# A change to a kernel

A Trainium2 kernel in raw Bass. Each change is traced through the code before it is run; then its result is given, and at the end why.

## The inputs

From the reference program:

~~~python
D_MODEL = 2048
BATCH = 1
SEQ = 256
DEPTH = 2
D_MIX = D_MODEL
D_POOL = D_MIX // 2
POOL_WINDOWS = (2, 4, 8, 16)
N_POOL_GROUPS = len(POOL_WINDOWS)
POOL_C = D_POOL // N_POOL_GROUPS
N_HEADS = 8
NOPE_DIM = 128
ROPE_DIM = 64
V_DIM = 128
D_ATT = N_HEADS * V_DIM
Q_LORA = D_MODEL // 4
KV_LORA = D_MODEL // 4
ROPE_THETA = 10000.0
Q_BLOCK = 128
D_IN = D_POOL + Q_LORA + KV_LORA + ROPE_DIM
D_FF = 5632
CONV_W = 3
PLE_DIM = 256
EPS = 1e-6
kernel_name = 'hybrid_pool_mla_convffn_ple'
_drawn_inputs = setup_inputs
def setup_inputs(seed: int = 0) -> dict:
    key = jax.random.key(seed)
    ks = jax.random.split(key, 24)
    f32 = jnp.float32
    def nrm(k, shape, fan_in):
        return jax.random.normal(k, shape, f32) * (fan_in ** -0.5)
    def gain(k, shape):
        return 1.0 + 0.02 * jax.random.normal(k, shape, f32)
    return {
        'x': jax.random.normal(ks[0], (BATCH, SEQ, D_MODEL), f32),
        'p': jax.random.normal(ks[1], (DEPTH, BATCH, SEQ, PLE_DIM), f32),
        'positions': jnp.broadcast_to(jnp.arange(SEQ, dtype=jnp.int32), (BATCH, SEQ)),
        'norm_mix_g': gain(ks[2], (DEPTH, D_MODEL)),
        'w_in': nrm(ks[3], (DEPTH, D_MODEL, D_IN), D_MODEL),
        'pool_w': nrm(ks[4], (DEPTH, N_POOL_GROUPS, POOL_C, POOL_C), POOL_C),
        'pool_scale': gain(ks[5], (DEPTH, D_POOL)),
        'q_norm_g': gain(ks[6], (DEPTH, Q_LORA)),
        'w_uq': nrm(ks[7], (DEPTH, Q_LORA, N_HEADS * (NOPE_DIM + ROPE_DIM)), Q_LORA),
        'kv_norm_g': gain(ks[8], (DEPTH, KV_LORA)),
        'w_ukv': nrm(ks[9], (DEPTH, KV_LORA, N_HEADS * (NOPE_DIM + V_DIM)), KV_LORA),
        'w_out': nrm(ks[10], (DEPTH, D_MIX, D_MODEL), D_MIX),
        'norm_ffn_g': gain(ks[11], (DEPTH, D_MODEL)),
        'w_up': nrm(ks[12], (DEPTH, D_MODEL, 2 * D_FF), D_MODEL),
        'conv_w': nrm(ks[13], (DEPTH, CONV_W, D_FF), CONV_W),
        'conv_b': 0.01 * jax.random.normal(ks[14], (DEPTH, D_FF), f32),
        'w_down': nrm(ks[15], (DEPTH, D_FF, D_MODEL), D_FF),
        'norm_ple_g': gain(ks[16], (DEPTH, D_MODEL)),
        'w_ple': nrm(ks[17], (DEPTH, PLE_DIM, D_MODEL), PLE_DIM),
        'w_ple_gate': nrm(ks[18], (DEPTH, D_MODEL, D_MODEL), D_MODEL),
        'final_norm_g': gain(ks[19], (D_MODEL,)),
    }
def setup_inputs(seed=0):
    import zlib
    import numpy as np
    out = dict(_drawn_inputs(seed))
    spreads = {}
    factors = {'norm_mix_g': 3.844,
     'pool_scale': 3.944,
     'q_norm_g': 8.0,
     'kv_norm_g': 8.0,
     'norm_ffn_g': 3.499,
     'conv_b': 8.0,
     'norm_ple_g': 8.0,
     'final_norm_g': 2.917}
    for name, (base, spread) in spreads.items():
        noise = np.random.default_rng([zlib.crc32(name.encode()), seed]).standard_normal(out[name].shape)
        drawn = base * np.exp(spread * noise) if base else spread * noise
        out[name] = __import__('jax').numpy.asarray(drawn.astype(out[name].dtype))
    for name, factor in factors.items():
        out[name] = (out[name] * factor).astype(out[name].dtype)
    return out
~~~

## The kernel

This version passes the check below. Parts that the changes do not touch are left out, as marked.

~~~python
from contextlib import ExitStack
import numpy as np
import concourse.bass as bass
from concourse import mybir
P = 128
F32 = mybir.dt.float32
F32R = mybir.dt.float32r
I32 = mybir.dt.int32
ACT = mybir.ActivationFunctionType
ALU = mybir.AluOpType
POOL_WINDOWS = (2, 4, 8, 16)
HEADS, NOPE, ROPE, VDIM = 8, 128, 64, 128
# ... lines 13 to 90 left out
def build(nc, x, p, positions, norm_mix_g, w_in, pool_w, pool_scale, q_norm_g, w_uq, kv_norm_g, w_ukv,
          w_out, norm_ffn_g, w_up, conv_w, conv_b, w_down, norm_ple_g, w_ple, w_ple_gate, final_norm_g, out):
    L, D, _ = w_in.shape
# ... lines 94 to 100 left out
    N_BLK, UNITS, KT = plan["n_blk"], plan["units"], plan["kt"]
    CH, BL, JB = plan["chunk"], plan["block"], plan["job"]
    CHUNKS, BLOCKS, JOBS = plan["chunks"], plan["blocks"], plan["jobs"]
    LKT = LORA // P
    PKT = D_POOL // P
# ... lines 106 to 112 left out
    SCALE = float(NOPE + ROPE) ** -0.5
# ... lines 114 to 132 left out
    POOL_S = 3 * KT
    FKT = D_FF // P
    TAP = [POOL_S + PKT + t * FKT for t in range(3)]
    BIAS = TAP[2] + FKT
    G_Q = BIAS + FKT
# ... lines 138 to 140 left out
    with ExitStack() as ctx:
        def sb(name, shape, dt=F32, scope=ctx):
            return scope.enter_context(nc.sbuf_tensor(name, shape, dt))
        def sem(name):
            return ctx.enter_context(nc.semaphore(name))
# ... lines 146 to 181 left out
        prm = prm_all[:, L, :]
# ... lines 183 to 217 left out
        with ExitStack() as scope:
            gate_f = sb("gate_f", [P, 4, S], scope=scope)
            up_f = sb("up_f", [P, 4, S], scope=scope)
            conv = sb("conv", [P, 4, S], scope=scope)
# ... lines 222 to 243 left out
        w_used = sem("w_used")
        pair_ready = sem("pair_ready")
        acc_free = [sem(f"acc_free{i}") for i in range(2)]
        t_ready = sem("t_ready")
        t_done = sem("t_done")
        x_landed = [sem(f"x_landed{i}") for i in range(N_BLK)]
        mix_landed = sem("mix_landed")
        rows_landed = sem("rows_landed")
        conv_landed = sem("conv_landed")
        lat_landed = sem("lat_landed")
        pos_landed = sem("pos_landed")
        p_landed = sem("p_landed")
        fin_landed = sem("fin_landed")
        stored = sem("stored")
        pool_setup = sem("pool_setup")
        dve_setup = sem("dve_setup")
        act_setup = sem("act_setup")
        prm_t = sem("prm_t")
        prm_ready = sem("prm_ready")
        h_ready = sem("h_ready")
        sq_done = sem("sq_done")
        sq_lat_done = sem("sq_lat_done")
        rstd_step = sem("rstd_step")
        rstd_done = sem("rstd_done")
        lat_norm = sem("lat_norm")
        hT_hi = sem("hT_hi")
        lat_hi = sem("lat_hi")
        kr_out = sem("kr_out")
        kr_step = sem("kr_step")
        kr_hi = sem("kr_hi")
        u_lo = sem("u_lo")
        win_step = sem("win_step")
        diff_done = sem("diff_done")
        diff_hi = sem("diff_hi")
        diff_lo = sem("diff_lo")
        qr_step = sem("qr_step")
        qr_hi = sem("qr_hi")
        qk_hi = sem("qk_hi")
        v_hi = sem("v_hi")
        ypool_hi = sem("ypool_hi")
        s_ready = sem("s_ready")
        e_done = sem("e_done")
        p_rec = sem("p_rec")
        p_norm = sem("p_norm")
        s_sum = sem("s_sum")
        pt_hi = sem("pt_hi")
        y_hi = sem("y_hi")
        rows_wide = sem("rows_wide")
        rows_done = sem("rows_done")
        gate_step = sem("gate_step")
        up_done = sem("up_done")
        gate_lo = sem("gate_lo")
        up_lo = sem("up_lo")
        conv_step = sem("conv_step")
        silu_done = sem("silu_done")
        conv_done = sem("conv_done")
        g_done = sem("g_done")
        g_hi = sem("g_hi")
        g_lo = sem("g_lo")
        p_hi = sem("p_hi")
        ple_step = sem("ple_step")
        fin_done = sem("fin_done")
        fin_gained = sem("fin_gained")
        fin_wide = sem("fin_wide")
        fin_step = sem("fin_step")
        fin_last = sem("fin_last")
        first_rows = sem("first_rows")
        h_part = sem("h_part")
        corners_zero = sem("corners_zero")
        corner_folded = sem("corner_folded")
        h_kept = sem("h_kept")
        s_step = sem("s_step")
        s_split_hi = sem("s_split_hi")
        s_split_lo = sem("s_split_lo")
        t_made = sem("t_made")
        staged = sem("staged")
        added = sem("added")
        stage_free = sem("stage_free")
        stage_seen = sem("stage_seen")
        sums = ((corner_b[:, 0], corner_b[:, 1], corner_b[:, 2], corner_b[:, 3]),
                (corner_3[:, 0], corner_3[:, 1], corner_3[:, 2], corner_4[:, :]))
        LAT_Q, LAT_KV = 0, LKT
        DIFF = 2 * LKT
        Q_T, K_T = 0, HEADS
        HJ = KT // 2
        SQ = N_BLK - 1
        STEPS = 4 + 2 + 2 + 4 + 5
        WIN_STEPS = 1 + 2 * (2 + 1) + sum(w.bit_length() for w in POOL_WINDOWS)
        def half_of(m):
            return m % HALF_SLOTS
        def span(m):
            i = m // 2 - CH["ckr"]
            n = LATE[i % len(LATE)] // 2 * LW if 0 <= i < 2 * len(LATE) else HALF
            return (m % 2) * n, n
        def block_ready(eng, l, b):
            eng.wait_ge(w_used, l * HALVES + (HALF_SLOTS + LAST[b] + 1))
        def halves_used(eng, l, m, w=None):
            base = l * HALVES if w is None else l * HALVES + w * UNIT_HALVES
            eng.wait_ge(w_used, base + (HALF_SLOTS + m + 1))
        def chunk_of(m):
            return m // 2 if m < M_DOWN else (m - EXTRA) // 2
        B11, B21, B22, T1, T3, T2, T4 = range(CORNERS)
        X_AT = (0, 1, 2, 3, 5, 8, 11, 14)
        FORM_AT = (4, 6, 7, 9, 10, 12, 13)
        X_APART, FORM_APART = tuple(range(8)), tuple(range(8, PHASE))
        T_ORDER = (T1, T3, T2, T4)
        FORM_IN = {B11: (0, 0), B21: (0, 1), B22: (1, 1), T1: (0, 0), T3: (1, 0), T2: (1, 1), T4: (0, 1)}
        Q_MIXED, X_MIXED = (3, 4), (0, 1, 2, 5)
# ... lines 352 to 374 left out
        def scalar_of(col):
            return prm[:, col:col + 1]
# ... lines 377 to 382 left out
        def _(sp):
# ... lines 384 to 414 left out
            def rows(w, l, k0, nk, cols, n):
                view = w.rearrange("l (k p) n -> l p k n", p=P)
                return view[bass.ds(l, 1), :, bass.ds(k0, nk), bass.ds(cols, n)].rearrange("l p k n -> p (l k) n")
            def square(w, l, k4, col):
                return rows(w, l, 4 * k4, 4, col, BLK), CHUNK, BLK
            def heads_cols(w, l, width, k0, nk, c0, n):
                view = w.rearrange("l (p k) (h c) -> l p (k h) c", k=LKT, c=width)
                return view[bass.ds(l, 1), :, HEADS * k0:HEADS * (k0 + nk), c0:c0 + n].rearrange(
                    "l p k n -> p (l k) n")
            for l in range(L):
# ... lines 425 to 452 left out
                load(l, c, (pool_w[bass.ds(l, 1)].rearrange("l g (k p) n -> p (l g k) n", p=P), CHUNK, 2 * P))
# ... lines 454 to 515 left out
        def _(pool):
# ... lines 517 to 548 left out
            def factor(done, src, dst, n_terms, step0, halved=False):
                k = 0
                pool.wait_ge(rstd_done, done + 1)
                if src.shape[-1] == N_BLK and len(src.shape) == 3:
                    pool.tensor_tensor(part[:, :, :], src[:, :, 0:2], src[:, :, 2:4], ALU.add).then_inc(rstd_step, 1)
                    pool.wait_ge(rstd_step, step0 + 1)
                    pool.tensor_tensor(mean[:, :], part[:, :, 0], part[:, :, 1], ALU.add).then_inc(rstd_step, 1)
                    pool.wait_ge(rstd_step, step0 + 2)
                    k, src = 2, mean[:, :]
                pool.tensor_tensor(mean[:, :], src, consts[:, n_terms, :], ALU.mult).then_inc(rstd_step, 1)
                pool.wait_ge(rstd_step, step0 + k + 1)
                pool.tensor_tensor(mean[:, :], mean[:, :], consts[:, C_EPS, :], ALU.add).then_inc(rstd_step, 1)
                pool.wait_ge(rstd_step, step0 + k + 2)
                ins = pool.tensor_tensor(dst[:, :], mean[:, :], consts[:, C_POWER, :], ALU.pow)
                if halved:
                    ins.then_inc(rstd_step, 1)
                    pool.wait_ge(rstd_step, step0 + k + 3)
                    ins = pool.tensor_tensor(dst[:, :], dst[:, :], consts[:, C_HALF, :], ALU.mult)
# ... lines 567 to 570 left out
            for l in range(L):
# ... lines 572 to 580 left out
                pool.dma_start(p_tok[:, :, :], p_v[bass.ds(l, 1)].rearrange("l p t n -> p (l t) n")).then_inc(
# ... lines 582 to 586 left out
                def products_added(v, second):
                    p1, p7, p6, p5 = sums[second]
                    j = 2 * second
                    for k, dst in ((B11, p1), (B21, h[:, 0, j * BLK:(j + 1) * BLK]),
# ... lines 591 to 594 left out
                        pool.dma_start(dst, stage[:, k, :], accum_op=ALU.add).then_inc(added, 16)
# ... lines 596 to 608 left out
            for j in range(N_BLK - 1):
                pool.wait_ge(h_ready, 3 * N_BLK * L + 1 + j)
                cols = slice(j * BLK, (j + 1) * BLK)
                pool.tensor_tensor(h_g[:, :, cols], h[:, :, cols],
                                   fin_g[:, cols].unsqueeze(1).broadcast_to([P, TT, BLK]), ALU.mult).then_inc(
# ... lines 614 to 617 left out
            for dst, a, b, op in ((part[:, :, 0], sumsq[:, :, 0], sumsq[:, :, 1], ALU.add),
                                  (part[:, :, 1], part[:, :, 0], sumsq[:, :, 2], ALU.add),
                                  (part[:, :, 0], part[:, :, 1], consts[:, C_D, :], ALU.mult),
                                  (part[:, :, 1], part[:, :, 0], consts[:, C_EPS, :], ALU.add)):
# ... lines 622 to 629 left out
        def _(act):
# ... lines 631 to 646 left out
            def steps(l, a, b):
                for m in range(a, b):
                    if l * HALVES + m + AHEAD < L * HALVES:
                        split(l, m + AHEAD)
            act.sem_inc(sq_done, TT)
            def gained(l, job, dst, kt, gain, done):
                act.wait_ge(t_ready, turned(l, job))
                for i in range(2):
                    ins = copy(dst[0][:, kt + i, :], tps[:, job % T_BANKS, i * S:(i + 1) * S], ACT.Copy,
                               scale=scalar_of(gain + i))
# ... lines 657 to 687 left out
            def last_tanh(l, t):
# ... lines 689 to 694 left out
                copy(sg[:, 1, t, :], acc[b % 2][:, t, :], ACT.Tanh, scale=rstd["ple"][:, t:t + 1]).then_inc(
# ... lines 696 to 698 left out
            for l in range(L):
# ... lines 700 to 724 left out
                def latent(i):
                    b = BL["cq"] + 2 * i
                    block_ready(act, l, b)
                    if i == 0:
                        act.wait_ge(rstd_done, 5 * l + 2)
                        for t in range(TT):
                            copy(lat[:, i, t, :], acc[b % 2][:, t, :], ACT.Copy,
                                 scale=rstd["mix"][:, t:t + 1]).then_inc(acc_free[b % 2], 1)
                    else:
                        for t in range(TT):
                            copy(kr_in[:, t, :], acc[b % 2][:, t, KVR:LW], ACT.Copy,
                                 scale=rstd["mix"][:, t:t + 1]).then_inc(kr_out, 1)
                        for t in range(TT):
                            copy(lat[:, i, t, LW:LORA], acc[b % 2][:, t, 0:KVR], ACT.Copy,
                                 scale=rstd["mix"][:, t:t + 1]).then_inc(acc_free[b % 2], 1)
# ... lines 740 to 754 left out
                for t in range(TT):
                    copy(lat[:, 1, t, 0:LW], acc[b % 2][:, t, 0:LW], ACT.Copy,
                         scale=rstd["mix"][:, t:t + 1]).then_inc(acc_free[b % 2], 1)
# ... lines 758 to 826 left out
                def pool_rows(n):
                    b = BL["poolw"] + n
                    block_ready(act, l, b)
                    for k in range(4):
                        kt = 4 * n + k
                        copy(xb[0][:, kt, :], acc[b % 2][:, k // 2, (k % 2) * S:(k % 2 + 1) * S], ACT.Copy,
                             scale=scalar_of(POOL_S + kt)).then_inc(ypool_hi, 1)
                for i in range(HEADS + 2):
# ... lines 835 to 840 left out
                        copy(xb[0][:, PKT + i - 2, :], tps[:, JY[i - 2] % T_BANKS, 0:S], ACT.Copy).then_inc(y_hi, 1)
                    if 1 <= i <= HEADS:
                        act.wait_ge(t_ready, turned(l, JT[i - 1]))
                        copy(pt[0][:, :], tps[:, JT[i - 1] % T_BANKS, 0:3 * P], ACT.Copy).then_inc(pt_hi, 1)
                    if i < HEADS:
                        act.wait_ge(s_ready, HEADS * l + i + 1)
                        copy(prob[:, i % 2, 0:P], prob[:, i % 2, 0:P], ACT.Exp, bias=nmx[:, i % 2, 0:1],
                             scale=SCALE, accum_out=psums[:, i % 2, 0:1])
                        copy(prob[:, i % 2, P:3 * P], prob[:, i % 2, P:3 * P], ACT.Exp, bias=nmx[:, i % 2, 1:2],
                             scale=SCALE, accum_out=psums[:, i % 2, 1:2]).then_inc(e_done, 1)
                    if i == 1:
                        pool_rows(1)
                        steps(l, 50, 51)
                    elif 1 < i <= HEADS:
                        steps(l, 49 + i, 50 + i)
                def norm_job(job0, i, dst, gain):
                    gained(l, job0 + i, dst, 2 * i, gain + 2 * i, hT_hi)
                def out_job(j):
                    for i in (2 * j, 2 * j + 1):
                        norm_job(JB["ffn_norm"], i, xa, G_FFN)
                steps(l, 59, 66)
                squares(l, 0, 1)
                out_job(0)
                steps(l, 66, 70)
                squares(l, 1, 2)
                out_job(1)
                steps(l, 70, 78)
                squares(l, 2, 3)
                out_job(2)
                steps(l, 78, 86)
                squares(l, 3, 4)
                out_job(3)
                def split_u(v, n, apart):
                    at, half = raw_half(n, apart)
                    c = CH["ffn"] + 2 * (KT // 4) + at
                    m = M_UNIT + n
                    act.wait_ge(raw_landed[c % RAW_SLOTS], l * (CHUNKS // RAW_SLOTS * 16)
                                + v * (UNIT_CHUNKS // RAW_SLOTS * 16) + (c // RAW_SLOTS * 16 + 16))
                    if form_of(n, apart) in T_ORDER:
                        act.wait_ge(t_made, made(l, v, n // PHASE, T_ORDER.index(form_of(n, apart)) + 1))
                    act.wait_ge(w_used, l * HALVES + v * UNIT_HALVES + (m + 1))
                    copy(w_hi[:, half_of(m), :], raw[:, c % RAW_SLOTS, half * HALF:(half + 1) * HALF],
                         ACT.Copy).then_inc(hi_done, 1)
                def gate_low(used):
                    for k in range(2):
                        used()
                        copy(gate_f[:, 2 * k:2 * k + 2, :], acc[k][:, :, S:2 * S], ACT.Copy).then_inc(gate_lo, 1)
                def silu(u):
                    act.wait_ge(conv_done, UNITS * l + u + 1)
                    copy(gate_f[:, :, :], conv[:, :, :], ACT.Silu).then_inc(silu_done, 1)
                def up_low(u, used):
# ... lines 892 to 902 stand in the diff
                    def go(a, b):
                        for n in range(a, b):
                            split_u(v, n + AHEAD, apart)
                    def take(second, k, bank, scale=None):
                        n = PHASE * second + (FORM_APART if apart and second else FORM_AT)[k]
                        halves_used(act, l, M_UNIT + n, v)
                        if k == B11:
                            act.wait_ge(stage_free, phases(l, v, second))
                        if scale is not None:
                            copy(stage[:, k, :], bank, ACT.Copy, scale=rstd["ffn"][:, scale:scale + 1]).then_inc(staged, 1)
                            return
                        copy(stage[:, k, :], bank, ACT.Copy).then_inc(staged, 1)
                    go(0, 2)
                    up_low(u - 1, lambda: halves_used(act, l, M_UNIT - 1, v))
                    go(2, 3)
                    act.wait_ge(g_done, UNITS * l + u)
                    copy(gt[0][:, :, :], conv[:, :, :], ACT.Copy).then_inc(g_hi, 1)
                    go(3, 5)
                    act.wait_ge(s_step, 4 * (UNITS - 1) * l + 4 * v + 4)
                    copy(s_hi[:, :, :, :].rearrange("p c k s -> p (c k s)"), up_f[:, :, :].rearrange("p a s -> p (a s)"),
                         ACT.Copy).then_inc(s_split_hi, 1)
                    go(5, 7)
                    take(0, B11, tps[:, 0, :])
                    go(7, 9)
                    take(0, B21, tps[:, 1, :], 0)
                    go(9, 10)
                    take(0, B22, tps[:, 2, :], 0)
                    go(10, 12)
                    take(0, T1, tps[:, 3, :])
                    go(12, 13)
                    take(0, T3, tps[:, 0, :])
                    go(13, 15)
                    take(0, T2, tps[:, 1, :])
# ... lines 936 to 942 stand in the diff
                        take(1, B11, acc[0][:, 0, :])
                        go(22, 24)
                        take(1, B21, acc[0][:, 1, :], 0)
                        go(24, 25)
                        take(1, B22, acc[1][:, 0, :], 0)
                        go(25, 27)
                        take(1, T1, acc[1][:, 1, :])
                        go(27, 28)
                        take(1, T3, acc[0][:, 0, :])
                        go(28, 30)
                        take(1, T2, acc[0][:, 1, :])
                        take(1, T4, acc[1][:, 0, :], 1)
                        return
                    go(21, 25)
                    up_low(u, lambda: halves_used(act, l, M_UNIT + PHASE + 7, v))
                    go(25, 26)
                    take(1, B11, acc[0][:, 0, :])
                    go(26, 27)
                    take(1, B21, acc[0][:, 1, :], 0)
                    act.wait_ge(g_done, UNITS * l + UNITS)
                    copy(xa[0][:, 0:4, :], conv[:, :, :], ACT.Copy).then_inc(g_hi, 1)
                    go(27, 28)
                    take(1, B22, acc[1][:, 0, :], 0)
                    go(28, 29)
                    take(1, T1, acc[1][:, 1, :])
                    go(29, 30)
                    take(1, T3, tps[:, 0, :])
                    take(1, T2, tps[:, 1, :])
                    take(1, T4, tps[:, 2, :], 1)
                first_unit()
                with act.Fori(1, UNITS - 1) as u:
                    unit(u, u - 1, False)
                unit(UNITS - 1, UNITS - 2, True)
                d0 = M_DOWN
                def ple_job(j):
                    for i in (2 * j, 2 * j + 1):
                        norm_job(JB["ple_norm"], i, xb, G_PLE)
                steps(l, d0, d0 + 1)
                act.wait_ge(t_ready, turned(l, JB["p"]))
                copy(ppt[0][:, :, :].rearrange("p a b -> p (a b)"), tps[:, JB["p"] % T_BANKS, :], ACT.Copy).then_inc(
                    p_hi, 1)
                steps(l, d0 + 1, d0 + 3)
                e0 = d0 + 2 * N_BLK
                def pw_out(i):
                    for k in range(2):
                        b = BL["ple"] + 4 * i + k
                        if k == 0:
                            act.wait_ge(pair_ready, 5 * l + 4 + i)
                        else:
                            block_ready(act, l, b)
                        for t in range(TT):
                            copy(pw[:, i, t, k * BLK:(k + 1) * BLK], acc[b % 2][:, t, :], ACT.Copy).then_inc(
                                acc_free[b % 2], 1)
                def gate_tanh(j):
# ... lines 997 to 1003 left out
                    for t in range(TT):
                        if j == N_BLK - 1:
                            last_tanh(l, t)
                        else:
                            copy(sg[:, j % 2, t, :], acc[b % 2][:, t, :], ACT.Tanh,
                                 scale=rstd["ple"][:, t:t + 1]).then_inc(acc_free[b % 2], 1)
# ... lines 1010 to 1042 left out
            def scale_rows(t):
                act.wait_ge(rstd_done, 5 * L + 2 + t)
                act.wait_ge(fin_gained, 2)
                copy(h_g[:, t, 0:2 * BLK], h_g[:, t, 0:2 * BLK], ACT.Copy, scale=rstd["final"][:, t:t + 1]).then_inc(
# ... lines 1047 to 1059 left out
        def _(dve):
# ... lines 1061 to 1076 left out
            dve.tensor_copy(prm[:, 0:KT], acc[1][:, 0, 0:KT]).then_inc(prm_ready, 1)
# ... lines 1078 to 1086 left out
            def steps(l, a, b):
                for m in range(a, b):
                    if l * HALVES + m + AHEAD < L * HALVES:
                        split(l, m + AHEAD)
            def lo(dst, src, hi, gain=None):
                if gain is None:
                    return dve.tensor_tensor(dst, src, hi.bitcast(F32), ALU.subtract)
                return dve.scalar_tensor_tensor(dst, src, gain, hi.bitcast(F32), ALU.mult, ALU.subtract)
# ... lines 1095 to 1110 left out
            def angles():
# ... lines 1112 to 1115 left out
                for t in range(TT):
                    step(dve.tensor_scalar(ang[:, t, :], inv_freq[:, :], pos_f[:, t:t + 1], None, ALU.mult))
                after()
                for i in range(2):
                    step(dve.tensor_scalar(turns[:, i], ang[:, :, :], float(1.0 / (2.0 * np.pi)), 0.25 * i, ALU.mult,
                                           ALU.add))
                after()
                magic = 1.5 * 2.0 ** 23
                step(dve.tensor_scalar(turns[:, :], turns[:, :], magic, None, ALU.add))
# ... lines 1125 to 1130 left out
                for i in range(2):
                    step(dve.scalar_tensor_tensor(red[:, i], turns[:, i], -parts[0], ang[:, :, :], ALU.mult, ALU.add))
                after()
                for c in parts[1:]:
                    step(dve.scalar_tensor_tensor(red[:, :], turns[:, :], -c, red[:, :], ALU.mult, ALU.add))
                    after()
                step(dve.tensor_scalar(red[:, 1], red[:, 1], float(np.pi / 2), None, ALU.add))
# ... lines 1138 to 1140 left out
            def all_gains():
# ... lines 1142 to 1147 left out
                dve.tensor_copy(prm[:, KT:N_PRM], prm_all[:, 0, KT:N_PRM]).then_inc(prm_ready, 1)
            for l in range(L):
# ... lines 1150 to 1165 left out
                def latent(i):
                    dve.wait_ge(rstd_done, 5 * l + 3 + i)
                    for t in range(TT):
                        ins = dve.tensor_scalar(lat[:, i, t, :], lat[:, i, t, :],
                                                rstd[("q", "kv")[i]][:, t:t + 1], None, ALU.mult)
# ... lines 1171 to 1185 left out
                dve.tensor_tensor(o1, x1, cos[:, :, :], ALU.mult)
                dve.tensor_tensor(kr_tmp[:, 0], x2, sin[:, :, :], ALU.mult)
                dve.tensor_tensor(o2, x2, cos[:, :, :], ALU.mult)
                dve.tensor_tensor(kr_tmp[:, 1], x1, sin[:, :, :], ALU.mult).then_inc(kr_step, 1)
                dve.wait_ge(kr_step, 3 * l + 1)
                dve.tensor_tensor(o1, o1, kr_tmp[:, 0], ALU.subtract)
                dve.tensor_tensor(o2, o2, kr_tmp[:, 1], ALU.add).then_inc(kr_step, 1)
                dve.wait_ge(kr_step, 3 * l + 2)
                dve.wait_ge(rstd_done, 5 * l + 2)
                for t in range(TT):
                    dve.tensor_scalar(u_pool[1][:, t, PAD:PAD + P], ident[:, :], 0.0, rstd["mix"][:, t:t + 1], ALU.mult,
                                      ALU.add)
# ... lines 1198 to 1215 left out
                def pooled(i):
# ... lines 1217 to 1220 left out
                    for k in range(2):
# ... lines 1222 to 1228 left out
                        win_next(dve.tensor_tensor(u[:, tiles, :], bank, u[:, tiles, :], ALU.add))
# ... lines 1230 to 1234 left out
                def by_mix_row(i):
                    u = u_pool[i][:, :, PAD:PAD + S]
                    win_ready()
                    win_next(dve.tensor_tensor(u, u, mix_row[:, :].unsqueeze(1).broadcast_to([P, 4, S]), ALU.mult))
                def windows(i, k):
# ... lines 1240 to 1244 left out
                    while shift < w:
                        to = win[:, flip]
                        win_ready()
                        win_next(dve.tensor_tensor(to[:, :, PAD:PAD + S], src[:, :, PAD:PAD + S],
                                                   src[:, :, PAD - shift:PAD + S - shift], ALU.add))
# ... lines 1250 to 1252 left out
                    win_next(dve.scalar_tensor_tensor(first, first, float(w),
                                                      inv_cnt[:, 0:w].unsqueeze(1).broadcast_to([P, 2, w]), ALU.mult,
                                                      ALU.mult))
                    win_ready()
                    dve.scalar_tensor_tensor(u[:, :, PAD:PAD + S], src[:, :, PAD:PAD + S], 1.0 / w,
                                             u[:, :, PAD:PAD + S], ALU.mult, ALU.subtract).then_inc(diff_done, 1)
# ... lines 1259 to 1277 left out
                for t in range(TT):
# ... lines 1279 to 1284 left out
                    dve.tensor_tensor(o1, q1, ct, ALU.mult)
                    dve.tensor_tensor(tmp[0], q2, st, ALU.mult).then_inc(qr_step, 1)
                    dve.tensor_tensor(o2, q2, ct, ALU.mult)
                    dve.tensor_tensor(tmp[1], q1, st, ALU.mult).then_inc(acc_free[b % 2], 1)
# ... lines 1289 to 1291 left out
                    dve.tensor_tensor(o2, o2, tmp[1], ALU.add).then_inc(qr_step, 1)
# ... lines 1293 to 1342 left out
                for i in range(HEADS + 2):
                    k = i % 2
                    if i < HEADS:
# ... lines 1346 to 1348 left out
                        dve.tensor_tensor(prob[:, k, 0:P], bank[:, P:2 * P], mask[:, P:2 * P], ALU.add).then_inc(
                            s_sum, 1)
                        dve.tensor_tensor_reduce(prob[:, k, P:3 * P], bank[:, 2 * P:4 * P], mask[:, :], 1.0, MASKED,
                                                 ALU.add, ALU.max, mx[:, k, 1:2])
                        dve.wait_ge(s_sum, HEADS * l + i + 1)
                        dve.tensor_tensor_reduce(prob[:, k, 0:P], bank[:, 0:P], prob[:, k, 0:P], 1.0, MASKED,
                                                 ALU.add, ALU.max, mx[:, k, 0:1]).then_inc(t_done, 1)
                        dve.wait_ge(t_done, JOBS * l + JS[i] + 1 + T_BANKS)
                        dve.tensor_scalar(nmx[:, k, :], mx[:, k, :], -SCALE, None, ALU.mult).then_inc(s_ready, 1)
# ... lines 1358 to 1369 left out
                    if i < HEADS:
# ... lines 1371 to 1373 left out
                        dve.tensor_scalar(prob[:, k, 0:P], prob[:, k, 0:P], prec[:, k, 0:1], None, ALU.mult)
                        dve.tensor_scalar(prob[:, k, P:3 * P], prob[:, k, P:3 * P], prec[:, k, 1:2], None,
                                          ALU.mult).then_inc(p_norm, 1)
# ... lines 1377 to 1383 left out
                def add_block(l, b, j, kept=None):
                    block_ready(dve, l, b)
                    for t in range(TT):
                        hb = h[:, t, j * BLK:(j + 1) * BLK]
                        if b < BL["ffn"]:
                            ins = dve.tensor_tensor(hb, acc[b % 2][:, t, :], hb, ALU.add)
# ... lines 1390 to 1401 left out
                def by_token(dst, src, t):
                    return dve.scalar_tensor_tensor(dst, src, rstd["ffn"][:, t:t + 1], dst, ALU.mult, ALU.add)
# ... lines 1404 to 1410 left out
                steps(l, 66, 68)
                add_block(l, BL["out"] + 1, 1)
                steps(l, 68, 70)
                out_job(1)
                steps(l, 70, 76)
                add_block(l, BL["out"] + 2, 2)
                steps(l, 76, 78)
                out_job(2)
                steps(l, 78, 84)
                add_block(l, BL["out"] + 3, 3)
                steps(l, 84, 86)
                out_job(3)
                def split_u(v, n, apart):
                    at, half = raw_half(n, apart)
                    slot = (CH["ffn"] + 2 * (KT // 4) + at) % RAW_SLOTS
                    m = M_UNIT + n
                    dve.wait_ge(hi_done, l * HALVES + v * UNIT_HALVES + (m + 1))
                    dve.wait_ge(w_used, l * HALVES + v * UNIT_HALVES + (m + 1))
                    dve.tensor_tensor(w_lo[:, half_of(m), :], raw[:, slot, half * HALF:(half + 1) * HALF],
                                      w_hi[:, half_of(m), :].bitcast(F32), ALU.subtract).then_inc(lo_done, 1)
                def t_sum(v, second, apart, k):
                    c = CH["ffn"] + 2 * (KT // 4) + PHASE_CHUNKS * second + (Q_APART if apart and second else Q_MIXED)[0]
                    corner = [raw[:, (c + i) % RAW_SLOTS, a * HALF:(a + 1) * HALF] for i in range(2) for a in range(2)]
                    b11, b21, b12, b22 = corner
                    if k == 1:
                        dve.wait_ge(raw_landed[(c + 1) % RAW_SLOTS], l * (CHUNKS // RAW_SLOTS * 16)
                                    + v * (UNIT_CHUNKS // RAW_SLOTS * 16) + ((c + 1) // RAW_SLOTS * 16 + 16))
                    else:
                        dve.wait_ge(t_made, made(l, v, second, k - 1))
                    dst, a, b = ((b11, b12, b11), (b12, b22, b12), (b22, b22, b11), (b21, b21, b22))[k - 1]
                    dve.tensor_tensor(dst, a, b, ALU.subtract).then_inc(t_made, 1)
                def s_sums(v, k):
                    a11, a12 = conv[:, 0:2, 0:P], conv[:, 2:4, 0:P]
                    a21, a22 = conv[:, 0:2, P:S], conv[:, 2:4, P:S]
                    s_f = up_f[:, :, :].rearrange("p c (k s) -> p c k s", k=2)
                    dst, a, b, op = ((s_f[:, 1], a21, a22, ALU.add), (s_f[:, 2], a11, a21, ALU.subtract),
                                     (s_f[:, 3], s_f[:, 1], a11, ALU.subtract),
                                     (s_f[:, 0], a12, s_f[:, 3], ALU.subtract))[k]
                    if k == 0:
                        dve.wait_ge(g_done, UNITS * l + v + 1)
                    elif k >= 2:
                        dve.wait_ge(s_step, 4 * (UNITS - 1) * l + 4 * v + k)
                    dve.tensor_tensor(dst, a, b, op).then_inc(s_step, 1)
                def tap(u, t, ft):
                    return prm[:, bass.ds(4 * u + (TAP[t] + ft), 1)]
                def gate_sum(u, k):
                    dve.wait_ge(gate_lo, 2 * UNITS * l + 2 * u + (k + 1))
                    dve.tensor_tensor(gate_f[:, 2 * k:2 * k + 2, :], acc[k][:, :, 0:S], gate_f[:, 2 * k:2 * k + 2, :],
                                      ALU.add).then_inc(gate_step, 1)
                    dve.wait_ge(gate_step, 3 * UNITS * l + 3 * u + (k + 1))
                    dve.sem_inc(acc_free[k], 2)
# ... lines 1462 to 1473 stand in the diff
                        dve.scalar_tensor_tensor(conv[:, ft, 1:S], gate_f[:, ft, 0:S - 1], tap(u, 1, ft), conv[:, ft, 1:S],
                                                 ALU.mult, ALU.add).then_inc(conv_step, 1)
                def tap_0(u):
                    for ft in range(4):
                        dve.wait_ge(conv_step, 8 * UNITS * l + 8 * u + (4 + ft + 1))
                        ins = dve.scalar_tensor_tensor(conv[:, ft, 2:S], gate_f[:, ft, 0:S - 2], tap(u, 0, ft),
                                                       conv[:, ft, 2:S], ALU.mult, ALU.add)
                    ins.then_inc(conv_done, 1)
                def up_sum(u):
                    dve.wait_ge(up_lo, UNITS * l + u + 1)
                    dve.tensor_tensor(up_f[:, :, :], tps[:, :, 0:S], up_f[:, :, :], ALU.add).then_inc(up_done, 1)
                    dve.wait_ge(up_done, UNITS * l + u + 1)
                    dve.sem_inc(t_done, 4)
                def gated(u):
                    dve.wait_ge(silu_done, UNITS * l + u + 1)
                    dve.tensor_tensor(conv[:, :, :], up_f[:, :, :], gate_f[:, :, :], ALU.mult).then_inc(g_done, 1)
                def first_unit():
                    m0 = 2 * CH["ffn"]
                    def rows_spread():
                        dve.wait_ge(rstd_done, 5 * l + 5)
                        for t in range(TT):
                            ins = dve.tensor_scalar(up_f[:, t, 0:P], ident[:, :], 0.0, rstd["ffn"][:, t:t + 1],
                                                    ALU.mult, ALU.add)
                        ins.then_inc(rows_wide, 1)
                    def rows_kept():
                        dve.wait_ge(t_ready, turned(l, JB["rows"]))
                        dve.tensor_copy(rstd_row[:, :], tps[:, JB["rows"] % T_BANKS, 0:S]).then_inc(t_done, ROWS_JOBS)
                        dve.wait_ge(t_done, JOBS * l + (JB["ffn"] + T_BANKS))
                        dve.sem_inc(rows_done, 1)
                    steps(l, m0 + 2, m0 + 4)
                    rows_spread()
                    steps(l, m0 + 4, m0 + 8)
                    rows_kept()
                    steps(l, m0 + 8, m0 + 9)
                    dve.wait_ge(rows_done, l + 1)
                    gate_sum(0, 0)
# ... lines 1510 to 1518 stand in the diff
                    steps(l, m0 + 13, m0 + 15)
                    steps(l, m0 + 15, m0 + 16)
                def corners_summed(second, k):
                    p1, p7, p6, p5 = sums[second]
                    dst, src = ((p6, p1), (p7, p6), (p6, p5), (p5, p7))[k]
                    if k == 0:
                        dve.wait_ge(stage_free, phases(l, UNITS - 2, second) + 1)
                    else:
                        dve.wait_ge(corner_folded, 8 * l + 4 * second + k)
                    dve.tensor_tensor(dst, dst, src, ALU.add).then_inc(corner_folded, 1)
                def unit(u, v, apart):
                    def go(a, b):
                        for n in range(a, b):
                            split_u(v, n + AHEAD, apart)
                    go(0, 2)
                    up_sum(u - 1)
                    gated(u - 1)
                    go(2, 3)
                    s_sums(v, 0)
                    s_sums(v, 1)
                    dve.wait_ge(g_hi, UNITS * l + u)
                    lo(gt[1][:, :, :], conv[:, :, :], gt[0][:, :, :]).then_inc(g_lo, 1)
                    s_sums(v, 2)
                    s_sums(v, 3)
                    go(3, 4)
                    t_sum(v, 0, apart, 1)
                    go(4, 5)
                    t_sum(v, 0, apart, 2)
                    dve.wait_ge(s_split_hi, (UNITS - 1) * l + u)
                    dve.tensor_tensor(s_lo[:, :, :, :].rearrange("p c k s -> p (c k s)"),
                                      up_f[:, :, :].rearrange("p a s -> p (a s)"),
                                      s_hi[:, :, :, :].rearrange("p c k s -> p (c k s)").bitcast(F32),
                                      ALU.subtract).then_inc(s_split_lo, 1)
                    go(5, 6)
                    t_sum(v, 0, apart, 3)
                    go(6, 7)
                    t_sum(v, 0, apart, 4)
                    go(7, 10)
                    go(10, 12)
                    go(12, 17)
# ... lines 1559 to 1567 stand in the diff
                        go(19, 20)
                        t_sum(v, 1, apart, 2)
                        tap_0(u)
                        go(20, 21)
                        t_sum(v, 1, apart, 3)
                        go(21, 22)
                        t_sum(v, 1, apart, 4)
                        go(22, 25)
                        go(25, 27)
                        go(27, 30)
                        return
                    tap_1(u)
                    go(19, 20)
                    tap_0(u)
                    corners_summed(0, 0)
                    corners_summed(0, 1)
                    go(20, 21)
                    t_sum(v, 1, apart, 1)
                    corners_summed(0, 2)
                    corners_summed(0, 3)
                    go(21, 22)
                    t_sum(v, 1, apart, 2)
                    t_sum(v, 1, apart, 3)
                    go(22, 23)
                    t_sum(v, 1, apart, 4)
                    go(23, 25)
                    up_sum(u)
                    gated(u)
                    go(25, 27)
                    dve.wait_ge(g_hi, UNITS * l + UNITS)
                    lo(xa[1][:, 0:4, :], conv[:, :, :], xa[0][:, 0:4, :]).then_inc(g_lo, 1)
                    go(27, 28)
                    go(28, 29)
                    go(29, 30)
                first_unit()
                with dve.Fori(1, UNITS - 1) as u:
                    unit(u, u - 1, False)
                unit(UNITS - 1, UNITS - 2, True)
                d0 = M_DOWN
                e0 = d0 + 2 * N_BLK
                bd = BL["ple"] - N_BLK
                def ple_job(j):
                    for i in (2 * j, 2 * j + 1):
                        gained(l, JB["ple_norm"] + i, xb, 2 * i, G_PLE + 2 * i, hT_hi, 3 * HJ * l + 2 * HJ + i + 1)
                steps(l, d0, d0 + 1)
                dve.wait_ge(p_hi, l + 1)
                two = lambda x: x[:, :, :].rearrange("p a b -> p (a b)")
                lo(two(ppt[1]), tps[:, JB["p"] % T_BANKS, :], two(ppt[0])).then_inc(t_done, P_JOBS)
                steps(l, d0 + 1, d0 + 2)
                for j in range(N_BLK):
                    if j < 2:
# ... lines 1619 to 1631 left out
                def last_gain(t, cols):
                    dve.wait_ge(fin_landed, 16)
                    dve.tensor_tensor(h_g[:, t, cols], h[:, t, cols], fin_g[:, cols], ALU.mult).then_inc(fin_last, 1)
                def mean_of(t):
                    dve.wait_ge(sq_done, TT * (3 * N_BLK * L + SQ + 1) + t + 1)
                    dve.wait_ge(rstd_step, STEPS * L + 4)
                    dve.scalar_tensor_tensor(mean[:, t:t + 1], sumsq[:, t, SQ:SQ + 1], 1.0 / D, part[:, t:t + 1, 1],
                                             ALU.mult, ALU.add).then_inc(fin_step, 1)
                def scaled(t, cols):
# ... lines 1641 to 1643 left out
                    dve.tensor_scalar(h_g[:, t, cols], h_g[:, t, cols], rstd["final"][:, t:t + 1], None,
                                      ALU.mult).then_inc(fin_done, 1)
                def gate(j):
# ... lines 1647 to 1653 left out
                    def opened(t):
                        sgt = sg[:, j % 2, t, :]
                        dve.scalar_tensor_tensor(sgt, sgt, 1.0, pw[:, j // 2, t, pj], ALU.add,
                                                 ALU.mult).then_inc(ple_step, 1)
                    def added(t):
                        hb = h[:, t, j * BLK:(j + 1) * BLK]
                        dve.wait_ge(ple_step, TT * N_BLK * l + TT * j + t + 1)
                        return dve.scalar_tensor_tensor(hb, sg[:, j % 2, t, :], 0.5, hb, ALU.mult, ALU.add)
# ... lines 1662 to 1692 left out
                if l < L - 1:
                    dve.tensor_copy(prm, prm_all[:, l + 1, :]).then_inc(prm_ready, 1)
# ... lines 1695 to 1706 left out
        def _(pe):
# ... lines 1708 to 1764 left out
            def turn_gains():
# ... lines 1766 to 1768 left out
                for l in range(L):
                    pe.transpose(acc[1][:, l, 0:ROWS_G], rows_g[:, l, :], ident[0:ROWS_G, 0:ROWS_G])
                    pe.transpose(acc[1][:, l, TAP[0]:TAP[2]], rows_c[0][:, l, :], ident[0:2 * FKT, 0:2 * FKT])
                    ins = pe.transpose(acc[1][:, l, TAP[2]:G_Q], rows_c[1][:, l, :], ident[0:2 * FKT, 0:2 * FKT])
# ... lines 1773 to 1807 left out
            for l in range(L):
# ... lines 1809 to 2074 left out
                def down(m, b, g, v=None, job=None):
                    for i in range(2):
# ... lines 2077 to 2079 left out
                        for k in range(2):
                            cols = slice(k * BLK, (k + 1) * BLK)
                            for t in range(TT):
                                tok = slice(t * P, (t + 1) * P)
                                ft = 2 * i + k
                                if job is None:
                                    dst = acc[b % 2][:, t, :]
                                elif ft == 0:
# ... lines 2088 to 2090 left out
                                ins = three(dst, g[0][:, ft, tok], g[1][:, ft, tok], hi[:, cols],
                                            lo[:, cols], ft == 0, ft == 3)
# ... lines 2093 to 2110 left out
                def first_unit():
                    m0 = 2 * CH["ffn"]
                    bank_of = gate_bank(BL["ffn"], None)
                    by_rows(m0, bank_of, 0, 2, None, True)
# ... lines 2115 to 2117 left out
                    by_rows(m0, bank_of, 2, 6)
# ... lines 2119 to 2124 left out
                    by_rows(m0, bank_of, 6, 8)
                    by_rows(m0 + 8, up_bank(JB["ffn"], None), 0, 8)
# ... lines 2127 to 2312 left out
~~~

## The check

Each version is built for the chip and then run in the instruction-level simulator with its race detector on. The run must end, and the outputs must be finite and agree with the reference within bounds. A version can fail by a data race, a semaphore race, a deadlock, NaN or inf, wrong values, a read of memory that it has not written, or a refusal by the build. The simulator fills memory that was never written with NaN and refuses most reads of bytes that still belong to an earlier tile. The race detector takes semaphore waits and drains, with what follows from them, as order. Queue order serves between TensorE's matmuls and transposes, except in the row-tile case below; on another engine it does not order a compute instruction's write after an earlier compute instruction's read, whatever the distance. It also counts as data races, when nothing orders them, two engines on one PSUM bank and 32-partition quadrant, reads included; two matmuls from different row tiles of one tiling mode into one bank and quadrant; and two Pool instructions in which different Q7 cores both read or both write the same 16 partitions, the cores being counted from each operand's start partition. A wait on an engine's compute instruction covers its earlier compute instructions. Most reads of SBUF or PSUM bytes last written under another tensor's name are refused, padding included.

## Change 1, to the kernel above

~~~diff
--- before.py
+++ after.py
@@ -892,11 +892,19 @@
                     used()
                     act.wait_ge(conv_done, UNITS * l + u + 1)
                     copy(up_f[:, :, :], tps[:, :, S:2 * S], ACT.Copy).then_inc(up_lo, 1)
+                def tap_2(u):
+                    act.wait_ge(gate_step, 3 * UNITS * l + 3 * u + 3)
+                    for ft in range(4):
+                        copy(conv[:, ft, :], gate_f[:, ft, :], ACT.Identity,
+                             bias=prm[:, bass.ds(4 * u + (BIAS + ft), 1)],
+                             scale=prm[:, bass.ds(4 * u + (TAP[2] + ft), 1)]).then_inc(conv_step, 1)
                 def first_unit():
                     m0 = 2 * CH["ffn"]
                     steps(l, m0 + 2, m0 + 9)
                     gate_low(lambda: block_ready(act, l, BL["ffn"]))
-                    steps(l, m0 + 9, m0 + 13)
+                    steps(l, m0 + 9, m0 + 11)
+                    tap_2(0)
+                    steps(l, m0 + 11, m0 + 13)
                     silu(0)
                     steps(l, m0 + 13, m0 + 16)
                 def unit(u, v, apart):
@@ -936,7 +944,9 @@
                     take(0, T4, tps[:, 2, :], 1)
                     go(15, 17)
                     gate_low(lambda: halves_used(act, l, M_UNIT + PHASE - 1, v))
-                    go(17, 21)
+                    go(17, 19)
+                    tap_2(u)
+                    go(19, 21)
                     silu(u)
                     if not apart:
                         go(21, 22)
@@ -1462,12 +1472,6 @@
                 def gate_normed():
                     dve.tensor_tensor(gate_f[:, :, :], gate_f[:, :, :],
                                       rstd_row[:, :].unsqueeze(1).broadcast_to([P, 4, S]), ALU.mult).then_inc(gate_step, 1)
-                def tap_2(u):
-                    dve.wait_ge(gate_step, 3 * UNITS * l + 3 * u + 3)
-                    for ft in range(4):
-                        dve.tensor_scalar(conv[:, ft, :], gate_f[:, ft, :], tap(u, 2, ft),
-                                          prm[:, bass.ds(4 * u + (BIAS + ft), 1)], ALU.mult,
-                                          ALU.add).then_inc(conv_step, 1)
                 def tap_1(u):
                     for ft in range(4):
                         dve.wait_ge(conv_step, 8 * UNITS * l + 8 * u + (ft + 1))
@@ -1510,9 +1514,7 @@
                     gate_sum(0, 1)
                     steps(l, m0 + 9, m0 + 10)
                     gate_normed()
-                    steps(l, m0 + 10, m0 + 11)
-                    tap_2(0)
-                    steps(l, m0 + 11, m0 + 12)
+                    steps(l, m0 + 10, m0 + 12)
                     tap_1(0)
                     steps(l, m0 + 12, m0 + 13)
                     tap_0(0)
@@ -1559,9 +1561,7 @@
                     gate_sum(u, 0)
                     gate_sum(u, 1)
                     gate_normed()
-                    go(17, 18)
-                    tap_2(u)
-                    go(18, 19)
+                    go(17, 19)
                     if not apart:
                         t_sum(v, 1, apart, 1)
                         tap_1(u)
~~~

### Trace

1. Hunks in order.
   - ACT gains `tap_2(u)`: it waits on `gate_step`, reads `gate_f` and two `prm` columns, writes `conv`, and increments `conv_step` four times.
   - ACT `first_unit`: `tap_2(0)` goes between `steps(l, m0 + 9, m0 + 11)` and `steps(l, m0 + 11, m0 + 13)`.
   - ACT `unit`: `tap_2(u)` goes between `go(17, 19)` and `go(19, 21)`, ahead of `silu(u)`.
   - DVE loses its `tap_2` definition, with its `gate_step` wait and four `conv_step` increments.
   - DVE `first_unit` now runs `steps(l, m0 + 10, m0 + 12)` and then `tap_1(0)`.
   - DVE `unit` now runs `go(17, 19)`, then `t_sum`/`tap_1` or, if apart, `tap_1`.
   No buffer, bank or shape is added.

2. Operands. The new instruction is `copy(conv[:, ft, :], gate_f[:, ft, :], ACT.Identity, bias=..., scale=...)`. By the Trainium skill's ScalarE page, ACTIVATE computes func(scale * in + bias), with [128,1] pointer operands allowed for both. This gives gate·tap + bias, as the DVE's mult then add did. Identity is filler in the activation sets. `conv` and `gate_f` are SBUF tensors [P, 4, S]. The `prm` slice is a [P, 1] column with a loop offset, and `u` on ACT comes from its own `act.Fori`. The body of `copy` is left out; existing calls pass it bias and scale, together in the Exp calls. Nothing illegal is visible.

3. Is `gate_f` complete before ACT reads it? ACT waits `gate_step >= 3*UNITS*l + 3*u + 3`. Per unit the increments are `gate_sum(u,0)`, `gate_sum(u,1)` and `gate_normed`, all on DVE, so the third is `gate_normed`. At l=0: u=0 needs 3, u=1 needs 6, u=10 needs 33 (UNITS = 5632/128/4 = 11). One engine increments, so the count names one instruction. Closed.

4. Does ACT overwrite `conv` while earlier readers are active? For u=1, v=0 the readers are DVE `s_sums`, DVE `lo(gt[1]..., conv...)`, and ACT `copy(gt[0][:, :, :], conv[:, :, :])`. The DVE readers precede `gate_normed` on DVE, whose increment ACT awaits; a wait on an engine's compute instruction covers its earlier compute instructions. ACT's own read increments `g_hi`, DVE waits `g_hi >= UNITS*l + u` before its `lo`, and `gate_normed` follows. ACT's wait therefore reaches its own read by way of DVE. The previous `silu` read is covered through `silu_done` in `gated(u - 1)`. The write-after-read question closes.

5. Deadlock? ACT in `unit` needs `gate_normed`, which needs `gate_lo` (ACT `gate_low`, before `go(17, 19)`) and DVE `go(12, 17)`, which needs ACT halves up to 16+AHEAD, already issued in `go(15, 17)`. DVE's `go(17, 19)` needs ACT's `go(17, 19)`, before `tap_2`. In `first_unit`, DVE reaches `gate_normed` after step m0+9, which ACT issues before `tap_2(0)`. `silu(u)` waits `conv_done` from `tap_0`, which needs DVE `go(19, 20)`; ACT's `go(19, 21)` precedes `silu(u)`. No cycle appears.

6. Who meets the waits on `conv_step`? Formerly DVE made all eight increments per unit, four by `tap_2` and four by `tap_1`, in one queue order. Now ACT makes four and DVE four. `tap_1(u)` has, per `ft`, `dve.wait_ge(conv_step, 8 * UNITS * l + 8 * u + (ft + 1))`, followed by a multiply-add into `conv[:, ft, 1:S]` with `.then_inc(conv_step, 1)`.
   For u=1, l=0 the base is 8 and the waits are 9, 10, 11, 12.
   - ft=0: needs 9. Only ACT's first tap can supply it, since DVE has not yet incremented.
   - DVE's tap 0 then adds one.
   - ft=1: needs 10. That can be ACT's taps 0 and 1, or ACT's tap 0 plus DVE's own tap 0.
   - ft=2: needs 11, which ACT 1 + DVE 2 also meets.
   - ft=3: needs 12, which ACT 1 + DVE 3 also meets.
   The wait no longer proves that ACT has written `conv[:, ft, :]`.

7. Does another wait force all four ACT taps before `tap_1`? Test `unit` first. DVE's latest `split_u` before `tap_1` is n = 18 in `go(17, 19)`: it waits `hi_done` for half 18+AHEAD, which ACT issues in its own `go(17, 19)`, before `tap_2(u)`. The next half, 19+AHEAD, comes after `tap_2` on ACT, but DVE waits for it only in `go(19, 20)`, after `tap_1`. In the mixed case `t_sum(v, 1, apart, 1)` stands between; it waits `raw_landed`, a DMA count for a chunk. The `w_used` wait concerns matmuls on earlier halves, which do not need ACT's half 19+AHEAD. No printed wait orders taps 1 to 3 of ACT before DVE's `tap_1`.

8. `first_unit` separately. DVE runs steps m0+10 and m0+11 before `tap_1(0)`, and ACT's step m0+11 stands after `tap_2(0)`. If the omitted `split` on DVE waits `hi_done` as `split_u` does, that wait covers `tap_2(0)` whole, so ACT's four increments are in place and unit 0 is sound. The lines of `split` are left out. Either way the loop's first trip, u=1, is unprotected, and u=10 (apart) has DVE run `go(17, 19)` then `tap_1(u)` directly, equally unprotected.

9. Other `conv_step` waits. `tap_0` waits 8u+5 to 8u+8; eight needs all of ACT's and DVE's increments, so `conv_done` covers `tap_2`. That protects `gate_f` from the `silu(u)` write and orders ACT's `prm` reads before the later `prm` refresh. For the start of the next unit, the total is 8(u+1), so the base is consistent.

10. Weighing. Values, operands, `gate_f`, the overwrite of `conv` and the progress of the queues all close. The fault is `conv_step`: two engines increment it without mutual order, and DVE's waits at 8u+2 to 8u+4 can be met by its own increments in place of ACT's. The consequence is a possible read of `conv[:, 1, :]` before ACT writes it, a data race, but the ambiguous wait precedes that access. The forecast is a semaphore race at `tap_1` in unit 1, with a data race on `conv` as the second possibility.

Verdict before the run: it fails with a semaphore race (chance of passing: 5 in 100).

### Result

The version failed with a semaphore race.

~~~text
SemaphoreRace: DVE (I-13785) waits for semaphore $170 conv_step >= 10, which can be met by Activation (I-2059) (incremented it to 10) and also by DVE (I-4707) (incremented it to 13): on hardware the wait may pass after either.
~~~

## Trying a fix

Step 6 found this: the DVE wait for 10 is `tap_1` at u=1, ft=1. Activation's second tap makes 10; the DVE increment to 13 is its own ft=0, 8+4+1. One wait for `8 * u + 4`, ahead of every DVE increment, leaves only ACT's four to meet it.

~~~diff
--- before.py
+++ after.py
@@ -1474,6 +1474,6 @@
                                       rstd_row[:, :].unsqueeze(1).broadcast_to([P, 4, S]), ALU.mult).then_inc(gate_step, 1)
                 def tap_1(u):
+                    dve.wait_ge(conv_step, 8 * UNITS * l + 8 * u + 4)
                     for ft in range(4):
-                        dve.wait_ge(conv_step, 8 * UNITS * l + 8 * u + (ft + 1))
                         dve.scalar_tensor_tensor(conv[:, ft, 1:S], gate_f[:, ft, 0:S - 1], tap(u, 1, ft), conv[:, ft, 1:S],
                                                  ALU.mult, ALU.add).then_inc(conv_step, 1)
~~~

Before the new wait the unit's only increments are ACT's four, so it proves all of `conv` written; DVE's own four come after it and still serve `tap_0` at 8u+5 to 8u+8. The next `tap_2` waits on a later `gate_step`. Totals stay eight per unit. ACT reaches `tap_2` without needing `tap_1`, so no cycle appears. The left-out body of `copy` and a hidden second fault are the remaining risks. Chance of passing: 90 in 100.

The patched version passed the check.

The run confirms that one wait for all four ACT taps clears the reported race and that no other fault shows in the check; the patched version was not run on a chip. The patch cures the fault and keeps `tap_2` on ACT, with more order than needed: DVE's ft = 0 tap now also waits for ACT's taps 1 to 3, so per-tile overlap between `tap_2` and `tap_1` is given up.

## Why change 1 failed

The rule is that an increment which a wait does not count, but which can stand in for one that it counts, must be ordered after the wait, or after the increments that the wait counted; it races when it is ordered after neither. DVE's ft = 0 increment comes before its wait for 10 and is not ordered after ACT's second increment. Before the change one DVE queue made all eight increments, so each count named one instruction.

A chip can be harmed too: the Trainium skill's overview says engines run in parallel and synchronize only through semaphores, so DVE could read `conv[:, 1, 1:S]` before ACT has written it. Wrong values on a chip: not run.

The trace in hindsight. Step 6 decided it, and step 7 closed off the `hi_done` wait of `go(17, 19)`, which covers only ACT halves ahead of `tap_2(u)`. The recounts of step 3 hold: `gate_step` needs 3, 6 and 33, and UNITS is 11.

Step 8 rested on the left-out `split`. The report starting in unit 1, not at a unit 0 wait, agrees with unit 0 being ordered. Step 2 rested on the left-out body of `copy`; the patched version keeps those operands and passed, which settles that for the check. The data race named second in step 10 is removed as well, since the patched version's DVE waits for all four ACT writes of `conv` before its first multiply-add. Step 9's totals stay as they were: eight increments per unit.

To carry over. When part of a chain that counts on one semaphore moves to another engine, recount each wait with the increments included that the waiter makes before that wait. If they can stand in for the other engine's, one way out is to wait for the other engine's whole count before the first of them; another is to give each engine its own semaphore.
